# A change to a kernel

A Trainium2 kernel in raw Bass for eight cores. Each change is traced through the code before it is run; then its result is given, and at the end why.

## The reference

~~~python
import jax, jax.numpy as jnp
from jax import lax
D_MODEL = 1024
BATCH = 8
SEQ = 4096
DEPTH = 4
GRID_W = 64
CTX_LEN = 256
D_FF = 2752
N_MOD = 9
EPS = 1e-6
D_FOURIER = D_MODEL // 2
FOURIER_CH = 128
FOURIER_GROUPS = D_FOURIER // FOURIER_CH
D_SGU = D_MODEL // 2
SGU_CH = 128
SGU_GROUPS = D_SGU // SGU_CH
CHUNK = 128
HEAD_DIM = 128
N_HEADS = D_MODEL // HEAD_DIM
N_KV_HEADS = 2
GROUP = N_HEADS // N_KV_HEADS
ROPE_AXIS_DIM = HEAD_DIM // 2
ROPE_THETA = 10000.0
Q_BLOCK = 128
def rms_norm(x, g):
    xf = x.astype(jnp.float32)
    y = xf * lax.rsqrt(jnp.mean(jnp.square(xf), axis=-1, keepdims=True) + EPS)
    return (y * g.astype(jnp.float32)).astype(x.dtype)
def adaln(cvec, w_mod, b_mod):
    m = jax.nn.silu(cvec) @ w_mod + b_mod
    m = m.reshape(m.shape[0], 1, N_MOD, D_MODEL)
    return [m[:, :, i] for i in range(N_MOD)]
def modulated_norm(x, g, shift, scale):
    return rms_norm(x, g) * (1 + scale) + shift
def swiglu(h, w_gu, w_down):
    gate, up = jnp.split(h @ w_gu, 2, axis=-1)
    return (jax.nn.silu(gate) * up) @ w_down
def ffn_half_step(x, mods, g, w_gu, w_down):
    shift, scale, gate = mods
    return x + 0.5 * gate * swiglu(modulated_norm(x, g, shift, scale), w_gu, w_down)
def fourier_mix(a):
    b_, n, _ = a.shape
    a4 = a.reshape(b_, n, FOURIER_GROUPS, FOURIER_CH).astype(jnp.float32)
    f = jnp.fft.fftn(a4, axes=(1, 3), norm="ortho").real
    return f.reshape(b_, n, D_FOURIER).astype(a.dtype)
def chunk_sgu(u, v, g_v, w_s, b_s):
    b_, n, _ = v.shape
    vh = rms_norm(v.reshape(b_, n, SGU_GROUPS, SGU_CH), g_v)
    vc = vh.reshape(b_, n // CHUNK, CHUNK, SGU_GROUPS, SGU_CH)
    mixed = jnp.einsum('hpq,bcqhd->bcphd', w_s, vc) + b_s.T[None, None, :, :, None]
    return u * mixed.reshape(b_, n, D_SGU)
def fourier_sgu_mixer(h, w_in, g_v, w_s, b_s, w_out):
    a, uv = jnp.split(h @ w_in, [D_FOURIER], axis=-1)
    u, v = jnp.split(jax.nn.gelu(uv), 2, axis=-1)
    out = jnp.concatenate([fourier_mix(a), chunk_sgu(u, v, g_v, w_s, b_s)], axis=-1)
    return out @ w_out
def axial_angles(rows):
    row = jnp.repeat(jnp.arange(rows, dtype=jnp.float32), GRID_W)
    col = jnp.tile(jnp.arange(GRID_W, dtype=jnp.float32), rows)
    inv_freq = ROPE_THETA ** (-jnp.arange(0, ROPE_AXIS_DIM, 2, dtype=jnp.float32) / ROPE_AXIS_DIM)
    return row[:, None] * inv_freq, col[:, None] * inv_freq
def rotate(x, ang):
    full = jnp.concatenate([ang, ang], axis=-1)[:, None, :]
    cos = jnp.cos(full).astype(x.dtype)
    sin = jnp.sin(full).astype(x.dtype)
    x1, x2 = jnp.split(x, 2, axis=-1)
    return x * cos + jnp.concatenate([-x2, x1], axis=-1) * sin
def axial_rope(x, ang_row, ang_col):
    xr, xc = jnp.split(x, 2, axis=-1)
    return jnp.concatenate([rotate(xr, ang_row), rotate(xc, ang_col)], axis=-1)
def project_kv(kv, g_k):
    b_, n, _ = kv.shape
    k, v = jnp.split(kv, 2, axis=-1)
    k = rms_norm(k.reshape(b_, n, N_KV_HEADS, HEAD_DIM), g_k)
    return k, v.reshape(b_, n, N_KV_HEADS, HEAD_DIM)
def project_q(q, g_q):
    b_, n, _ = q.shape
    return rms_norm(q.reshape(b_, n, N_HEADS, HEAD_DIM), g_q)
def gqa_attend(q, k, v):
    b_, nq = q.shape[:2]
    qg = q.reshape(b_, nq, N_KV_HEADS, GROUP, HEAD_DIM)
    s = jnp.einsum('bqkgd,bskd->bkgqs', qg, k, preferred_element_type=jnp.float32) * (HEAD_DIM ** -0.5)
    p = jax.nn.softmax(s, axis=-1).astype(v.dtype)
    o = jnp.einsum('bkgqs,bskd->bqkgd', p, v)
    return o.reshape(b_, nq, N_HEADS * HEAD_DIM)
def blocked_attention(q, k_all, v_all):
    b_, n = q.shape[:2]
    n_blk = n // Q_BLOCK
    qb = jnp.moveaxis(q.reshape(b_, n_blk, Q_BLOCK, N_HEADS, HEAD_DIM), 1, 0)
    o = lax.map(lambda qblk: gqa_attend(qblk, k_all, v_all), qb)
    return jnp.moveaxis(o, 0, 1).reshape(b_, n, N_HEADS * HEAD_DIM)
def setup_inputs(seed: int = 0) -> dict:
    key = jax.random.key(seed)
    ks = jax.random.split(key, 24)
    n_even = (DEPTH + 1) // 2
    n_odd = DEPTH // 2
    def nrm(k, shape, fan_in, s=1.0):
        return s * jax.random.normal(k, shape, jnp.float32) * (fan_in ** -0.5)
    def gain(k, shape):
        return 1.0 + 0.05 * jax.random.normal(k, shape, jnp.float32)
    return {
        "x": jax.random.normal(ks[0], (BATCH, SEQ, D_MODEL), jnp.float32),
        "c": jax.random.normal(ks[1], (BATCH, D_MODEL), jnp.float32),
        "ctx": jax.random.normal(ks[2], (BATCH, CTX_LEN, D_MODEL), jnp.float32),
        "c_ctx": jax.random.normal(ks[3], (D_MODEL,), jnp.float32),
        "w_mod": nrm(ks[4], (DEPTH, D_MODEL, N_MOD * D_MODEL), D_MODEL, 0.5),
        "b_mod": 0.02 * jax.random.normal(ks[5], (DEPTH, N_MOD * D_MODEL), jnp.float32),
        "g_ffn1": gain(ks[6], (DEPTH, D_MODEL)),
        "w_ffn1_gu": nrm(ks[7], (DEPTH, D_MODEL, 2 * D_FF), D_MODEL),
        "w_ffn1_down": nrm(ks[8], (DEPTH, D_FF, D_MODEL), D_FF),
        "g_mix": gain(ks[9], (DEPTH, D_MODEL)),
        "g_ffn2": gain(ks[10], (DEPTH, D_MODEL)),
        "w_ffn2_gu": nrm(ks[11], (DEPTH, D_MODEL, 2 * D_FF), D_MODEL),
        "w_ffn2_down": nrm(ks[12], (DEPTH, D_FF, D_MODEL), D_FF),
        "g_final": gain(ks[13], (D_MODEL,)),
        "w_in_ab": nrm(ks[14], (n_even, D_MODEL, D_FOURIER + 2 * D_SGU), D_MODEL),
        "g_v": gain(ks[15], (n_even, SGU_GROUPS, SGU_CH)),
        "w_s": nrm(ks[16], (n_even, SGU_GROUPS, CHUNK, CHUNK), CHUNK, 0.5),
        "b_s": 1.0 + 0.02 * jax.random.normal(ks[17], (n_even, SGU_GROUPS, CHUNK), jnp.float32),
        "w_out_ab": nrm(ks[18], (n_even, D_FOURIER + D_SGU, D_MODEL), D_FOURIER + D_SGU),
        "w_qkv": nrm(ks[19], (n_odd, D_MODEL, (N_HEADS + 2 * N_KV_HEADS) * HEAD_DIM), D_MODEL),
        "g_q": gain(ks[20], (n_odd, HEAD_DIM)),
        "g_k": gain(ks[21], (n_odd, HEAD_DIM)),
        "w_o": nrm(ks[22], (n_odd, N_HEADS * HEAD_DIM, D_MODEL), N_HEADS * HEAD_DIM),
    }
def reference(x, c, ctx, c_ctx, w_mod, b_mod, g_ffn1, w_ffn1_gu, w_ffn1_down, g_mix,
              g_ffn2, w_ffn2_gu, w_ffn2_down, g_final, w_in_ab, g_v, w_s, b_s, w_out_ab,
              w_qkv, g_q, g_k, w_o):
    n_tok = x.shape[1]
    ROWS = n_tok // GRID_W
    ang_row, ang_col = axial_angles(ROWS)
    q_cols = N_HEADS * HEAD_DIM
    for l in range(DEPTH):
        last = l == DEPTH - 1
        even = l % 2 == 0
        j = l // 2
        mx = adaln(c, w_mod[l], b_mod[l])
        mc = adaln(c_ctx[None], w_mod[l], b_mod[l])
        ctx_live = (not last) or (not even)
        x = ffn_half_step(x, mx[0:3], g_ffn1[l], w_ffn1_gu[l], w_ffn1_down[l])
        if ctx_live:
            ctx = ffn_half_step(ctx, mc[0:3], g_ffn1[l], w_ffn1_gu[l], w_ffn1_down[l])
        hx = modulated_norm(x, g_mix[l], mx[3], mx[4])
        if even:
            out_x = fourier_sgu_mixer(hx, w_in_ab[j], g_v[j], w_s[j], b_s[j], w_out_ab[j])
            if not last:
                hc = modulated_norm(ctx, g_mix[l], mc[3], mc[4])
                out_c = fourier_sgu_mixer(hc, w_in_ab[j], g_v[j], w_s[j], b_s[j], w_out_ab[j])
        else:
            hc = modulated_norm(ctx, g_mix[l], mc[3], mc[4])
            qkv_x = hx @ w_qkv[j]
            q_x = axial_rope(project_q(qkv_x[..., :q_cols], g_q[j]), ang_row, ang_col)
            k_x, v_x = project_kv(qkv_x[..., q_cols:], g_k[j])
            k_x = axial_rope(k_x, ang_row, ang_col)
            if last:
                k_c, v_c = project_kv(hc @ w_qkv[j][:, q_cols:], g_k[j])
            else:
                qkv_c = hc @ w_qkv[j]
                k_c, v_c = project_kv(qkv_c[..., q_cols:], g_k[j])
                q_c = project_q(qkv_c[..., :q_cols], g_q[j])
                out_c = gqa_attend(q_c, k_c, v_c) @ w_o[j]
            k_all = jnp.concatenate([k_x, k_c], axis=1)
            v_all = jnp.concatenate([v_x, v_c], axis=1)
            out_x = blocked_attention(q_x, k_all, v_all) @ w_o[j]
        x = x + mx[5] * out_x
        x = ffn_half_step(x, mx[6:9], g_ffn2[l], w_ffn2_gu[l], w_ffn2_down[l])
        if not last:
            ctx = ctx + mc[5] * out_c
            ctx = ffn_half_step(ctx, mc[6:9], g_ffn2[l], w_ffn2_gu[l], w_ffn2_down[l])
    return rms_norm(x, g_final)
~~~

## The kernel

This version passes the check below. Parts that the changes do not touch are left out, as marked.

~~~python
import numpy as np
from contextlib import ExitStack
import ml_dtypes
import concourse.bass as bass
import concourse.mybir as mybir
from concourse.bass_utils import run_bass_kernel_spmd
F32 = mybir.dt.float32
BF16 = mybir.dt.bfloat16
AF = mybir.ActivationFunctionType
ALU = mybir.AluOpType
AX = mybir.AxisListType
D = 1024
# ... lines 13 to 15 left out
KC = 8
# ... lines 17 to 19 left out
HD = 128
NH = 8
NKV = 2
class Res:
    __slots__ = ("w", "r")
    def __init__(self):
        self.w = None
        self.r = {}
def mkres(n):
    return [Res() for _ in range(n)]
# ... lines 30 to 33 left out
class Prog:
    def __init__(self, nc, es):
        self.nc = nc
        self.es = es
        self.eng = {}
        for name, e in (("pe", nc.tensor), ("act", nc.scalar), ("dve", nc.vector),
                        ("pool", nc.gpsimd), ("sp", nc.sync)):
            sem = es.enter_context(nc.semaphore("s_" + name))
            self.eng[name] = dict(e=e, sem=sem, cnt=0, seen={})
# ... lines 43 to 45 left out
    def chan(self, kind="sp"):
        lst = self.ch_kind.setdefault(kind, [])
        idx = self.ch_kidx.get(kind, 0)
        if idx == len(lst):
            sem = self.es.enter_context(self.nc.semaphore("c%s%d" % (kind, idx)))
            c = Chan(sem)
            lst.append(c)
            self.pool_ch.append(c)
        self.ch_kidx[kind] = idx + 1
        return lst[idx]
# ... lines 56 to 65 left out
    def _deps(self, en, reads, writes):
        evs = {}
        def add(ev):
# ... lines 69 to 73 left out
        for r in reads:
            add(r.w)
        for r in writes:
            add(r.w)
            for ev in r.r.values():
                add(ev)
# ... lines 80 to 89 left out
    def op(self, en, fn, reads=(), writes=()):
        self._deps(en, reads, writes)
        E = self.eng[en]
        ins = fn(E["e"])
        E["cnt"] += 1
        ins.then_inc(E["sem"], 1)
        ev = (E["sem"], E["cnt"], en)
        self._commit(ev, reads, writes)
        return ev
    def dma(self, en, ch, out, in_, reads=(), writes=()):
        self._deps(en, reads, writes)
        E = self.eng[en]
        ins = E["e"].dma_start(out=out, in_=in_)
        ch.cnt += 16
        ins.then_inc(ch.sem, 16)
        ev = (ch.sem, ch.cnt, None)
        self._commit(ev, reads, writes)
        return ev
    def barrier(self):
        sp = self.eng["sp"]
        for name, E in self.eng.items():
            if name != "sp" and E["cnt"] > 0:
                self._wait("sp", (E["sem"], E["cnt"], name))
        for c in self.pool_ch:
            if c.cnt:
                self._wait("sp", (c.sem, c.cnt, None))
        sp["cnt"] += 1
        sp["e"].sem_inc(sp["sem"], 1)
        ev = (sp["sem"], sp["cnt"], "sp")
        for name in self.eng:
            if name != "sp":
# ... lines 121 to 129 left out
class Seq:
    def __init__(self, ap, T, s, nt):
        self.ap = ap
        self.T = T
        self.s = s
        self.nt = nt
        self.ntiles = T // nt
        self.res = mkres(self.ntiles)
    def tile_ap(self, i, c0=0, c1=KC):
        return self.ap[c0 * 128:c1 * 128, i * self.nt:(i + 1) * self.nt].rearrange(
            "(k p) t -> p k t", p=128)
_UID = [0]
SKIP = set()
def sb(es, nc, name, shape, dt):
    _UID[0] += 1
    return es.enter_context(nc.sbuf_tensor("%s_%d" % (name, _UID[0]), shape, dt))
def prologue(P, g):
    nc = P.nc
    L = g.L
    R_c = Res()
    P.op("dve", lambda e: e.memset(g.ones_dm[:, :], 1.0 / D), writes=[R_c])
# ... lines 151 to 157 stand in the diff
    P.dma("sp", ch, g.dftc_f[:, :, :], g.d_dftc.rearrange("a p n -> p a n"), writes=[R_c])
    P.op("dve", lambda e: e.tensor_copy(out=g.rotm[:, :], in_=g.rotm_f[:, :]), reads=[R_c], writes=[R_c])
    P.op("dve", lambda e: e.tensor_copy(out=g.dftc[:, :, :], in_=g.dftc_f[:, :, :]), reads=[R_c], writes=[R_c])
    with ExitStack() as es:
        crow = sb(es, nc, "crow", [1, 2, D], F32)
        grow = sb(es, nc, "grow", [1, 3 * L + 1, D], F32)
        qkrow = sb(es, nc, "qkrow", [1, 4, HD], F32)
        brow = sb(es, nc, "brow", [1, NMOD * D], F32)
        R_brow = Res()
        ch_b = P.chan()
        sc = sb(es, nc, "sc", [128, KC, 2], F32)
        NP = 9
        PW = NMOD * D // NP
        wm = [sb(es, nc, "wm%d" % i, [128, KC, PW], BF16) for i in range(2)]
        scb = sb(es, nc, "scb", [128, KC, 2], BF16)
        R_rows = Res()
        ch2 = P.chan()
        P.dma("sp", ch2, crow[0:1, 0, :], g.d_c[0:1, :], writes=[R_rows])
        P.dma("sp", ch2, crow[0:1, 1, :], g.d_cctx[0:1, :], writes=[R_rows])
        for n, dt_ in enumerate((g.d_gffn1, g.d_gmix, g.d_gffn2)):
            P.dma("sp", ch2, grow[0:1, n * L:(n + 1) * L, :], dt_[0:1, :, :], writes=[R_rows])
        P.dma("sp", ch2, grow[0:1, 3 * L, :], g.d_gfinal[0:1, :], writes=[R_rows])
        n_odd = max(L // 2, 1)
        P.op("dve", lambda e: e.memset(qkrow[0:1, :, :], 1.0), writes=[R_rows])
        P.dma("sp", ch2, qkrow[0:1, 0:n_odd, :], g.d_gq[0:1, :, :], writes=[R_rows])
        P.dma("sp", ch2, qkrow[0:1, 2:2 + n_odd, :], g.d_gk[0:1, :, :], writes=[R_rows])
        ps = g.ps
        Rp = g.Rps
        for k in range(KC):
            for s in range(2):
                P.op("pe", lambda e, k=k, s=s: e.matmul(ps[0][:, 2 * k + s:2 * k + s + 1],
                                                       lhsT=crow[0:1, s, k * 128:(k + 1) * 128],
                                                       rhs=g.one11[0:1, 0:1], start=True, stop=True),
                     reads=[R_rows, R_c], writes=[Rp[0]])
        R_sc = Res()
# ... lines 193 to 196 left out
        for n in range(ng):
            for k in range(KC):
                P.op("pe", lambda e, n=n, k=k: e.matmul(ps[1][:, n * KC + k:n * KC + k + 1],
                                                       lhsT=grow[0:1, n, k * 128:(k + 1) * 128],
                                                       rhs=g.one11[0:1, 0:1], start=True, stop=True),
                     reads=[R_rows, R_c], writes=[Rp[1]])
        for n in range(4):
            P.op("pe", lambda e, n=n: e.matmul(ps[1][:, ng * KC + n:ng * KC + n + 1],
                                               lhsT=qkrow[0:1, n, :], rhs=g.one11[0:1, 0:1],
                                               start=True, stop=True),
                 reads=[R_rows, R_c], writes=[Rp[1]])
        P.op("dve", lambda e: e.tensor_copy(out=g.gT[:, :, :].rearrange("p n k -> p (n k)"),
                                            in_=ps[1][:, 0:ng * KC]), reads=[Rp[1]], writes=[g.R_mods])
        P.op("dve", lambda e: e.tensor_copy(out=g.gqk[:, 0:4], in_=ps[1][:, ng * KC:ng * KC + 4]),
             reads=[Rp[1]], writes=[g.R_mods])
        P.op("dve", lambda e: e.tensor_scalar(out=g.gqk[:, 4:6], in0=g.gqk[:, 0:2], scalar1=float(HD) ** -0.5,
                                              scalar2=None, op0=ALU.mult), reads=[g.R_mods], writes=[g.R_mods])
        R_wm = mkres(2)
        chw = [P.chan("pool"), P.chan("pool")]
        pi = 0
        for l in range(L):
            P.dma("sp", ch_b, brow[0:1, :], g.d_bmod[0:1, l, :], writes=[R_brow])
            for pc in range(NP):
                slot = pi % 2
                P.dma("pool", chw[slot], wm[slot][:, :, :],
                      g.d_wmod[l, :, pc * PW:(pc + 1) * PW].rearrange("(k p) n -> p k n", p=128),
                      writes=[R_wm[slot]])
                bank = 2 + slot
                for cc in range(PW // 128):
                    gc = pc * (PW // 128) + cc
                    for k in range(KC):
                        P.op("pe", lambda e, k=k, cc=cc, slot=slot, bank=bank: e.matmul(
                            ps[bank][:, 2 * cc:2 * cc + 2], lhsT=wm[slot][:, k, cc * 128:(cc + 1) * 128],
                            rhs=scb[:, k, :], start=(k == 0), stop=False),
                            reads=[R_wm[slot], R_sc], writes=[Rp[bank]])
                    P.op("pe", lambda e, cc=cc, gc=gc, l=l, bank=bank: e.matmul(
                        ps[bank][:, 2 * cc:2 * cc + 2], lhsT=brow[0:1, gc * 128:(gc + 1) * 128],
                        rhs=g.one11[0:1, 0:2], start=False, stop=True),
                        reads=[R_brow, R_c], writes=[Rp[bank]])
                nch = PW // 128
                P.op("dve", lambda e, l=l, pc=pc, bank=bank, nch=nch: e.tensor_copy(
                    out=g.mods[:, l, pc * nch:(pc + 1) * nch, :].rearrange("p c s -> p (c s)"),
                    in_=ps[bank][:, 0:2 * nch]), reads=[Rp[bank]], writes=[g.R_mods])
                pi += 1
        for l in range(L):
            for n in range(3):
                sh_i, sc_i, gt_i = 3 * n, 3 * n + 1, 3 * n + 2
                P.op("dve", lambda e, l=l, n=n, sc_i=sc_i: e.tensor_scalar(
                    out=g.GS[:, l, n, :, :], in0=g.mods[:, l, sc_i * KC:(sc_i + 1) * KC, :], scalar1=1.0,
                    scalar2=None, op0=ALU.add), reads=[g.R_mods], writes=[g.R_mods])
                P.op("dve", lambda e, l=l, n=n: e.tensor_tensor(
                    out=g.GS[:, l, n, :, :], in0=g.GS[:, l, n, :, :],
                    in1=g.gT[:, n * L + l, :].unsqueeze(2).broadcast_to([128, KC, 2]), op=ALU.mult),
                    reads=[g.R_mods], writes=[g.R_mods])
                P.op("dve", lambda e, l=l, n=n, gt_i=gt_i: e.tensor_scalar(
                    out=g.GT[:, l, n, :, :], in0=g.mods[:, l, gt_i * KC:(gt_i + 1) * KC, :],
                    scalar1=(1.0 if n == 1 else 0.5), scalar2=None, op0=ALU.mult),
                    reads=[g.R_mods], writes=[g.R_mods])
# ... lines 255 to 258 left out
def to_feature_major(P, g, src, seq):
    nc = P.nc
    with ExitStack() as es:
        xin = [sb(es, nc, "xin%d" % i, [128, D], F32) for i in range(3)]
        xo = [sb(es, nc, "xo%d" % i, [128, KC, 512], F32) for i in range(2)]
        R_in = mkres(3)
        R_o = mkres(2)
        ch_in = [P.chan() for _ in range(3)]
        ch_o = [P.chan() for _ in range(2)]
        nq = seq.nt // 128
        cnt = 0
        for i in range(seq.ntiles):
            so = i % 2
            for q in range(nq):
# ... lines 273 to 275 left out
                P.dma("sp", ch_in[si], xin[si][:, :], src[r0:r0 + 128, :], writes=[R_in[si]])
# ... lines 277 to 288 left out
            P.dma("sp", ch_o[so], seq.tile_ap(i), xo[so][:, :, :seq.nt], reads=[R_o[so]], writes=[seq.res[i]])
# ... lines 290 to 325 left out
def final_phase(P, g, seq, dst):
    nc = P.nc
    L = g.L
    with ExitStack() as es:
        xt = [sb(es, nc, "fxt%d" % i, [128, KC, 512], F32) for i in range(2)]
        R_x = [mkres(KC) for _ in range(2)]
# ... lines 332 to 342 left out
        nt = seq.nt
        oc = 0
        for i in range(seq.ntiles):
# ... lines 346 to 348 left out
            P.dma("sp", ch_x[sx], xt[sx][:, :, :nt], seq.tile_ap(i), reads=[seq.res[i]], writes=R_x[sx])
# ... lines 350 to 354 left out
            for qq in range(nt // 256):
                so = oc % 2
# ... lines 357 to 378 left out
def ffn_phase(P, g, jobs):
# ... lines 380 to 390 left out
    for jb, (l_, n_, _, _, supers) in enumerate(jobs):
# ... lines 392 to 398 left out
    NS = len(sup_idx)
    with ExitStack() as es:
# ... lines 401 to 403 left out
        xt = [sb(es, nc, "f_xt%d" % i, [128, KC, 512], F32) for i in range(3)]
# ... lines 405 to 409 left out
        R_x = [mkres(KC) for _ in range(3)]
# ... lines 411 to 414 left out
        ch_st = [P.chan() for _ in range(3)]
# ... lines 416 to 418 left out
        def load_group(jb, gidx, slot):
            l_, n_, d_wgu, d_wdown, _ = jobs[jb]
# ... lines 421 to 426 left out
        def load_wdown(jb, qs=(0, 1, 2, 3)):
            l_, n_, d_wgu, d_wdown, _ = jobs[jb]
# ... lines 429 to 434 left out
        def load(t):
            seq, ti, jj, jb = tiles[t]
            s3 = t % 3
            P.dma("sp", ch_x[s3], xt[s3][:, :, :seq.nt], seq.tile_ap(ti), reads=[seq.res[ti]], writes=R_x[s3])
        def norm(t):
            seq, ti, jj, jb = tiles[t]
            s3 = t % 3
            emit_modnorm(P, g, jobs[jb][0], jobs[jb][1], seq.s, xt[s3], R_x[s3], seq.nt, hT, jj * 512, R_h[jj], W)
        def store(t):
            seq, ti, jj, jb = tiles[t]
            s3 = t % 3
            P.dma("sp", ch_st[s3], seq.tile_ap(ti), xt[s3][:, :, :seq.nt], reads=R_x[s3], writes=[seq.res[ti]])
        def phaseA(t, slot, a0, a1):
            seq, ti, jj, jb = tiles[t]
# ... lines 449 to 471 left out
        def phaseB(t, hook=None):
            seq, ti, jj, jb = tiles[t]
# ... lines 474 to 477 left out
            for dch in range(KC):
                ob = 5 + (st["ocnt"] % 2)
# ... lines 480 to 498 left out
        for si, (jb, ids) in enumerate(sup_idx):
            nxt = sup_idx[si + 1][1] if si + 1 < NS else []
            for gidx in range(NG):
                slot = st["gi"] % 2
# ... lines 503 to 542 left out
def even_mixer(P, g, l, seqs):
    nc = P.nc
    j = l // 2
    with ExitStack() as es:
# ... lines 547 to 566 left out
        for seq in seqs:
            T = seq.T
            nt = seq.nt
            ntk = T // 128
            with ExitStack() as es2:
# ... lines 572 to 575 left out
                with ExitStack() as es3:
# ... lines 577 to 598 left out
                        P.dma("sp", ch_x1, xt1[:, :, :nt], seq.tile_ap(ti), reads=[seq.res[ti]], writes=R_x1)
# ... lines 600 to 667 left out
                    pend = None
                    cc = 0
                    for ti in range(seq.ntiles):
                        m1_u(ti)
                        for q in range(nq):
# ... lines 673 to 677 left out
                            else:
                                if pend is not None:
                                    m1_sgu(*pend)
                                pend = (ti, q, c)
# ... lines 682 to 687 left out
                with ExitStack() as es3:
                    xt = [sb(es3, nc, "e_xt%d" % i, [128, KC, 512], F32) for i in range(2)]
                    R_x = [mkres(KC) for _ in range(2)]
                    ch_x = [P.chan(), P.chan()]
                    ch_st = [P.chan(), P.chan()]
# ... lines 693 to 706 left out
                    for b in range(nblk):
                        sx = b % 2
                        P.dma("sp", ch_x[sx], xt[sx][:, :, :NB], seq.tile_ap(b), reads=[seq.res[b]], writes=R_x[sx])
# ... lines 710 to 731 left out
                        for dch in range(KC):
                            ob = 4 + dch % 2
# ... lines 734 to 743 left out
                            P.op("dve", lambda e, ob=ob, dch=dch, sx=sx: e.scalar_tensor_tensor(
                                out=xt[sx][:, dch, :NB], in0=g.ps[ob][:, :NB], scalar=g.GT[:, l, 1, dch, seq.s:seq.s + 1],
                                in1=xt[sx][:, dch, :NB], op0=ALU.mult, op1=ALU.add),
                                reads=[g.Rps[ob], R_x[sx][dch], g.R_mods], writes=[R_x[sx][dch]])
                        P.dma("sp", ch_st[sx], seq.tile_ap(b), xt[sx][:, :, :NB], reads=R_x[sx], writes=[seq.res[b]])
                P.barrier()
def odd_mixer(P, g, l, seqx, seqc, last):
    nc = P.nc
    j = l // 2
    T = seqx.T
    TK = T + TC
    nkt = TK // 128
    ntx = seqx.ntiles
    with ExitStack() as es:
        kT = sb(es, nc, "o_kT", [128, NKV, TK], BF16)
        vtok = sb(es, nc, "o_v", [128, nkt, NKV * HD], BF16)
        qT = sb(es, nc, "o_qT", [128, NH, TK], BF16)
        R_k = [mkres(ntx + 1) for _ in range(NKV)]
        R_v = mkres(nkt)
        R_q = [mkres(ntx + 1) for _ in range(NH)]
        with ExitStack() as es2:
            wqkv = sb(es2, nc, "o_wqkv", [128, KC, 1536], BF16)
            R_wq = Res()
            chw = P.chan("pool")
            P.dma("pool", chw, wqkv[:, :, :], g.d_wqkv[j, :, :].rearrange("(k p) n -> p k n", p=128), writes=[R_wq])
            xt = sb(es2, nc, "o_xt", [128, KC, 512], F32)
            R_x = mkres(KC)
            ch_x = P.chan()
            hT = sb(es2, nc, "o_hT", [128, KC, 512], BF16)
            R_h = mkres(KC)
            W = alloc_norm_work(es2, nc, 0)
            cs_t = [sb(es2, nc, "o_cs%d" % i, [128, 2, 512], F32) for i in range(2)]
            R_cs = mkres(2)
            ch_cs = [P.chan(), P.chan()]
            t1f = [sb(es2, nc, "o_t1f%d" % i, [128, 512], F32) for i in range(2)]
            t1b = [sb(es2, nc, "o_t1b%d" % i, [128, 512], BF16) for i in range(2)]
            hsq = [sb(es2, nc, "o_hsq%d" % i, [128, 512], BF16) for i in range(2)]
            hsd = [sb(es2, nc, "o_hsd%d" % i, [128, 512], F32) for i in range(2)]
            hrs = [sb(es2, nc, "o_hrs%d" % i, [128, 512], F32) for i in range(2)]
            ta = [sb(es2, nc, "o_ta%d" % i, [128, 512], F32) for i in range(2)]
            tb = [sb(es2, nc, "o_tb%d" % i, [128, 512], F32) for i in range(2)]
            R_t1f, R_t1b, R_hsq, R_hsd, R_hrs, R_ta, R_tb = (mkres(2) for _ in range(7))
            state = dict(hc=0)
            def head_proj(wc0, nt):
                hs = state["hc"] % 2
                state["hc"] += 1
# ... lines 790 to 795 left out
            def head_finish(gcol, hs, nt, rope, sx, dst_ap, Rdst):
# ... lines 797 to 799 left out
                P.op("act", lambda e: e.activation(out=t1f[hs][:, :nt], in_=g.ps[bank][:, :nt], func=AF.Identity,
                                                   scale=g.gqk[:, gcol:gcol + 1]),
                     reads=[g.Rps[bank], g.R_mods], writes=[R_t1f[hs]])
                if rope:
                    P.op("act", lambda e: e.activation(out=t1b[hs][:, :nt], in_=g.ps[bank][:, :nt], func=AF.Identity,
                                                       scale=g.gqk[:, gcol:gcol + 1]),
                         reads=[g.Rps[bank], g.R_mods], writes=[R_t1b[hs]])
# ... lines 807 to 813 left out
                P.op("act", lambda e: e.activation(out=hsd[hs][:, :nt], in_=g.ps[sbank][:, :nt], func=AF.Ln,
                                                   bias=g.eps_t[:, 0:1], scale=1.0),
                     reads=[g.Rps[sbank]], writes=[R_hsd[hs]])
                P.op("act", lambda e: e.activation(out=hrs[hs][:, :nt], in_=hsd[hs][:, :nt], func=AF.Exp, scale=-0.5),
                     reads=[R_hsd[hs]], writes=[R_hrs[hs]])
                if rope:
                    P.op("pool", lambda e: e.tensor_tensor(out=ta[hs][:, :nt], in0=t1f[hs][:, :nt],
                                                           in1=cs_t[sx][:, 0, :nt], op=ALU.mult),
                         reads=[R_t1f[hs], R_cs[sx]], writes=[R_ta[hs]])
                    P.op("dve", lambda e: e.tensor_tensor(out=tb[hs][:, :nt], in0=g.ps[rbank][:, :nt],
                                                          in1=cs_t[sx][:, 1, :nt], op=ALU.mult),
                         reads=[g.Rps[rbank], R_cs[sx]], writes=[R_tb[hs]])
                    P.op("pool", lambda e: e.tensor_tensor(out=ta[hs][:, :nt], in0=ta[hs][:, :nt], in1=tb[hs][:, :nt],
                                                           op=ALU.add), reads=[R_ta[hs], R_tb[hs]], writes=[R_ta[hs]])
                    P.op("dve", lambda e: e.tensor_tensor(out=dst_ap, in0=ta[hs][:, :nt], in1=hrs[hs][:, :nt],
                                                          op=ALU.mult), reads=[R_ta[hs], R_hrs[hs]], writes=[Rdst])
                else:
                    P.op("dve", lambda e: e.tensor_tensor(out=dst_ap, in0=t1f[hs][:, :nt], in1=hrs[hs][:, :nt],
                                                          op=ALU.mult), reads=[R_t1f[hs], R_hrs[hs]], writes=[Rdst])
            tiles = [(seqx, ti) for ti in range(ntx)] + [(seqc, 0)]
            for idx, (seq, ti) in enumerate(tiles):
                nt = seq.nt
                sx = idx % 2
                col0 = ti * nt if seq.s == 0 else T
                rope = seq.s == 0
                P.dma("sp", ch_x, xt[:, :, :nt], seq.tile_ap(ti), reads=[seq.res[ti]], writes=R_x)
                if rope:
                    P.dma("sp", ch_cs[sx], cs_t[sx][:, :, :nt],
                          g.d_rope[:, :, col0:col0 + nt].rearrange("a p n -> p a n"), writes=[R_cs[sx]])
                emit_modnorm(P, g, l, 1, seq.s, xt, R_x, nt, hT, 0, R_h, W)
                for q in range(nt // 128):
                    tk = col0 // 128 + q
# ... lines 846 to 849 left out
                    P.op("act", lambda e, tk=tk: e.copy(out=vtok[:, tk, :], in_=g.ps[1][:, 0:256]),
                         reads=[g.Rps[1]], writes=[R_v[tk]])
                hl = [(1024 + h * 128, 2 + j, kT[:, h, col0:col0 + nt], R_k[h][idx]) for h in range(NKV)]
                if not (last and seq.s == 1):
                    hl += [(h * 128, 4 + j, qT[:, h, col0:col0 + nt], R_q[h][idx]) for h in range(NH)]
                hs_next = head_proj(hl[0][0], nt)
                for hi, (wc0, gcol, dst_ap, Rdst) in enumerate(hl):
                    hs = hs_next
                    if hi + 1 < len(hl):
                        hs_next = head_proj(hl[hi + 1][0], nt)
                    head_finish(gcol, hs, nt, rope, sx, dst_ap, Rdst)
        P.barrier()
        with ExitStack() as es2:
            wo = sb(es2, nc, "o_wo", [128, KC, D], BF16)
            R_wo = Res()
            chw_o = P.chan("pool")
            P.dma("pool", chw_o, wo[:, :, :], g.d_wo[j, :, :].rearrange("(k p) n -> p k n", p=128), writes=[R_wo])
            xt = [sb(es2, nc, "o_xt%d" % i, [128, KC, 512], F32) for i in range(2)]
# ... lines 868 to 989 stand in the diff
    g = G()
    g.L = L
    n_even = (L + 1) // 2
    n_odd = max(L // 2, 1)
    def din(name, shape, dt=F32):
        return nc.dram_tensor(name, shape, dt, kind="ExternalInput").ap()
    g.d_x = din("x", [T, D])
    g.d_ctx = din("ctx", [TC, D])
    g.d_c = din("c", [1, D])
    g.d_cctx = din("c_ctx", [1, D])
    g.d_wmod = din("w_mod", [L, D, NMOD * D])
    g.d_bmod = din("b_mod", [1, L, NMOD * D])
    g.d_gffn1 = din("g_ffn1", [1, L, D])
# ... lines 1003 to 1015 left out
    g.d_gq = din("g_q", [1, n_odd, HD])
    g.d_gk = din("g_k", [1, n_odd, HD])
    g.d_wo = din("w_o", [n_odd, D, D])
    g.d_ident = din("k_ident", [128, 128])
    g.d_rot = din("k_rot", [128, 128])
    g.d_dftc = din("k_dftc", [2, 128, 128])
    g.d_dftx = din("k_dftx", [2, T, T], BF16)
    g.d_dftctx = din("k_dftctx", [2, TC, TC], BF16)
    g.d_rope = din("k_rope", [2, 128, T])
    y = nc.dram_tensor("y", [T, D], F32, kind="ExternalOutput").ap()
    xT = nc.dram_tensor("xT_scr", [D, T], F32).ap()
    cT = nc.dram_tensor("cT_scr", [D, TC], F32).ap()
    if debug_stream:
        dbg_x = nc.dram_tensor("dbg_x", [D, T], F32, kind="ExternalOutput").ap()
# ... lines 1030 to 1036 stand in the diff
        g.ones_dm = sb(es, nc, "ones_dm", [128, 128], BF16)
# ... lines 1038 to 1044 stand in the diff
        g.rotm = sb(es, nc, "rotm", [128, 128], BF16)
        g.dftc_f = sb(es, nc, "dftc_f", [128, 2, 128], F32)
        g.dftc = sb(es, nc, "dftc", [128, 2, 128], BF16)
        g.mods = sb(es, nc, "mods", [128, L, NMOD * KC, 2], F32)
        g.gT = sb(es, nc, "gT", [128, 3 * L + 1, KC], F32)
        g.gqk = sb(es, nc, "gqk", [128, 8], F32)
        g.GS = sb(es, nc, "GS", [128, L, 3, KC, 2], F32)
        g.GT = sb(es, nc, "GT", [128, L, 3, KC, 2], F32)
        P.op("dve", lambda e: e.memset(g.eps_t[:, :], EPS), writes=[g.R_mods])
        seqx = Seq(xT, T, 0, 512)
        seqc = Seq(cT, TC, 1, 256)
        prologue(P, g)
        to_feature_major(P, g, g.d_x, seqx)
        to_feature_major(P, g, g.d_ctx, seqc)
        ffn_phase(P, g, [(0, 0, g.d_wgu1, g.d_wd1, make_supers(seqx, seqc))])
        for l in range(L):
            last = l == L - 1
            even = l % 2 == 0
            if even:
                if "even" not in SKIP:
                    even_mixer(P, g, l, [seqx] if (last or "evenctx" in SKIP) else [seqx, seqc])
            else:
                if "odd" not in SKIP:
                    odd_mixer(P, g, l, seqx, seqc, last)
            jobs = [(l, 2, g.d_wgu2, g.d_wd2, make_supers(seqx, None if last else seqc))]
            if not last:
                jobs.append((l + 1, 0, g.d_wgu1, g.d_wd1, make_supers(seqx, seqc)))
            ffn_phase(P, g, jobs)
        if debug_stream:
            chd = P.chan()
            P.dma("sp", chd, dbg_x[:, :], xT[:, :], reads=seqx.res, writes=[g.R_out])
            P.dma("sp", chd, dbg_c[:, :], cT[:, :], reads=seqc.res, writes=[g.R_out])
        final_phase(P, g, seqx, y)
    return nc
def host_constants(T):
# ... lines 1080 to 1083 left out
    for base in (0, 64):
        for jj in range(32):
            rot[base + jj + 32, base + jj] = -1.0
            rot[base + jj, base + jj + 32] = 1.0
    k["k_rot"] = rot
    def dft(n, scale):
        idx = np.arange(n, dtype=np.int64)
        m = (idx[:, None] * idx[None, :]) % n
        ang = 2.0 * np.pi * m.astype(np.float64) / n
# ... lines 1093 to 1095 left out
    cx, sx = dft(T, T ** -0.5)
# ... lines 1097 to 1100 left out
    rows = T // GRID_W
# ... lines 1102 to 1107 left out
    k["k_rope"] = np.stack([np.cos(full).T, np.sin(full).T]).astype(np.float32)
    return k
_CACHE = {}
def make_in_maps(inputs, T, L, B):
# ... lines 1112 to 1142 left out
    shared.update(host_constants(T))
# ... lines 1144 to 1147 left out
    for b in range(B):
        m = dict(shared)
# ... lines 1150 to 1152 left out
        maps.append(m)
    return maps
def kernel(**inputs):
    x = np.asarray(inputs["x"])
    B, T, _ = x.shape
    L = 4
    key = (T, L)
    if key not in _CACHE:
        _CACHE[key] = build_program(T, L)
    nc = _CACHE[key]
    maps = make_in_maps(inputs, T, L, B)
    res = run_bass_kernel_spmd(nc, maps, core_ids=list(range(B)))
    out = np.stack([np.asarray(res.results[b]["y"], dtype=np.float32) for b in range(B)], axis=0)
    return out
~~~

## The check

Each version is built for the chip and then run in the instruction-level simulator with its race detector on. The run must end, and the outputs must be finite and agree with the reference within bounds. A version can fail by a data race, a semaphore race, a deadlock, NaN or inf, wrong values, a read of memory that it has not written, or a refusal by the build. The simulator fills memory that was never written with NaN and refuses most reads of bytes that still belong to an earlier tile.

## Change 1, to the kernel above

~~~diff
--- before.py
+++ after.py
@@ -151,7 +151,9 @@
     P.op("dve", lambda e: e.memset(g.ones_hd[:, :], 1.0 / HD), writes=[R_c])
     P.op("dve", lambda e: e.memset(g.ones_1[:, :], 1.0), writes=[R_c])
     P.op("dve", lambda e: e.memset(g.one11[:, :], 1.0), writes=[R_c])
-    P.op("dve", lambda e: e.memset(g.ones_f[:, :], 1.0), writes=[R_c])
+    P.op("dve", lambda e: e.memset(g.ones_b[:, :], 1.0), writes=[R_c])
+    P.op("dve", lambda e: e.memset(g.ones_q[:, :], 0.0), writes=[R_c])
+    P.op("dve", lambda e: e.memset(g.ones_q[:, 0:1], 1.0), writes=[R_c])
     ch = P.chan()
     P.dma("sp", ch, g.ident[:, :], g.d_ident[:, :], writes=[R_c])
     P.dma("sp", ch, g.rotm_f[:, :], g.d_rot[:, :], writes=[R_c])
@@ -868,122 +870,181 @@
             R_x = [mkres(KC) for _ in range(2)]
             ch_x = [P.chan(), P.chan()]
             ch_st = [P.chan(), P.chan()]
-            pT = [sb(es2, nc, "o_pT%d" % i, [128, 2, 512], BF16) for i in range(3)]
-            R_p = [mkres(2) for _ in range(3)]
+            NPT = 6
+            pT = [sb(es2, nc, "o_pT%d" % i, [128, 2, 512], BF16) for i in range(NPT)]
+            R_p = mkres(NPT)
             acc = [sb(es2, nc, "o_acc%d" % i, [128, 2, 512], F32) for i in range(2)]
             R_acc = mkres(2)
+            tot = sb(es2, nc, "o_tot", [128, 512], F32)
+            thi = sb(es2, nc, "o_thi", [128, 512], BF16)
+            tlo = sb(es2, nc, "o_tlo", [128, 512], BF16)
+            R_tot, R_thi, R_tlo = Res(), Res(), Res()
             oT = [sb(es2, nc, "o_oT%d" % i, [128, NH, 512], BF16) for i in range(2)]
             R_o = [mkres(NH) for _ in range(2)]
             lden = sb(es2, nc, "o_lden", [128, 512], F32)
             rden = sb(es2, nc, "o_rden", [128, 512], F32)
             R_lden, R_rden = Res(), Res()
-            state = dict(pc=0, hcnt=0)
-            pend_head = []
-            pend_proj = []
             qtiles = [(seqx, ti) for ti in range(ntx)] + ([] if last else [(seqc, 0)])
-            if "oddA2" in SKIP:
-                qtiles = []
+            DEN = 7
+            PROJ = 0
             def load_x(idx):
                 seq, ti = qtiles[idx]
                 sx = idx % 2
                 P.dma("sp", ch_x[sx], xt[sx][:, :, :seq.nt], seq.tile_ap(ti), reads=[seq.res[ti]], writes=R_x[sx])
-            def finish_head(h, a, nt, obank, dbank, so):
-                P.op("dve", lambda e: e.tensor_tensor(out=acc[a][:, 0, :nt], in0=acc[a][:, 0, :nt], in1=acc[a][:, 1, :nt],
-                                                      op=ALU.add), reads=[R_acc[a]], writes=[R_acc[a]])
-                P.op("pe", lambda e: e.matmul(g.ps[dbank][:, :nt], lhsT=g.ones_f[:, :], rhs=acc[a][:, 0, :nt],
-                                              start=True, stop=True), reads=[R_acc[a]], writes=[g.Rps[dbank]])
-                P.op("act", lambda e: e.activation(out=lden[:, :nt], in_=g.ps[dbank][:, :nt], func=AF.Ln),
-                     reads=[g.Rps[dbank]], writes=[R_lden])
+            steps = []
+            for idx, (seq, ti) in enumerate(qtiles):
+                kts = list(range(nkt)) if seq.s == 0 else list(range(T // 128, nkt))
+                npair = len(kts) // 2
+                npe = 6 if npair > 6 else 0
+                for h in range(NH):
+                    for pi in range(npair):
+                        steps.append((idx, h, pi, npair, npe, kts[2 * pi], kts[2 * pi + 1]))
+            def kres(kt):
+                return (kt * 128 // seqx.nt) if kt * 128 < T else ntx
+            def sbanks(s):
+                b0 = 1 + 2 * (s % 2)
+                return b0, b0 + 1
+            def emit_scores(s):
+                idx, h, pi, npair, npe, ka, kb = steps[s]
+                seq, ti = qtiles[idx]
+                nt = seq.nt
+                kvh = h // (NH // NKV)
+                col0 = ti * nt if seq.s == 0 else T
+                qidx = ti if seq.s == 0 else ntx
+                for bank, kt in zip(sbanks(s), (ka, kb)):
+                    P.op("pe", lambda e: e.matmul(
+                        g.ps[bank][:, :nt], lhsT=kT[:, kvh, kt * 128:(kt + 1) * 128], rhs=qT[:, h, col0:col0 + nt],
+                        start=True, stop=True), reads=[R_k[kvh][kres(kt)], R_q[h][qidx]], writes=[g.Rps[bank]])
+            def emit_exp(s):
+                nt = qtiles[steps[s][0]][0].nt
+                b0, b1 = sbanks(s)
+                P.op("act", lambda e: e.activation(out=pT[s % NPT][:, :, :nt], in_=g.psum[:, b0:b1 + 1, :nt], func=AF.Exp),
+                     reads=[g.Rps[b0], g.Rps[b1]], writes=[R_p[s % NPT]])
+            def emit_pv(s, hc):
+                idx, h, pi, npair, npe, ka, kb = steps[s]
+                nt = qtiles[idx][0].nt
+                kvh = h // (NH // NKV)
+                ob = 5 + hc % 2
+                for half, kt in enumerate((ka, kb)):
+                    P.op("pe", lambda e: e.matmul(
+                        g.ps[ob][:, :nt], lhsT=vtok[:, kt, kvh * 128:(kvh + 1) * 128], rhs=pT[s % NPT][:, half, :nt],
+                        start=(pi == 0 and half == 0), stop=(pi == npair - 1 and half == 1)),
+                        reads=[R_v[kt], R_p[s % NPT]], writes=[g.Rps[ob]])
+            def emit_acc(s, hc):
+                idx, h, pi, npair, npe, ka, kb = steps[s]
+                nt = qtiles[idx][0].nt
+                a = hc % 2
+                if pi == 0:
+                    P.op("dve", lambda e: e.tensor_copy(out=acc[a][:, :, :nt], in_=pT[s % NPT][:, :, :nt]),
+                         reads=[R_p[s % NPT]], writes=[R_acc[a]])
+                else:
+                    P.op("dve", lambda e: e.tensor_tensor(out=acc[a][:, :, :nt], in0=acc[a][:, :, :nt],
+                                                          in1=pT[s % NPT][:, :, :nt], op=ALU.add),
+                         reads=[R_p[s % NPT], R_acc[a]], writes=[R_acc[a]])
+            def emit_den(s):
+                idx, h, pi, npair, npe, ka, kb = steps[s]
+                nt = qtiles[idx][0].nt
+                first = npair - npe
+                for ss, pp in ((s - 1, pi - 1), (s, pi)):
+                    for half in range(2):
+                        gq = ((pp - first) % 2) * 2 + half
+                        P.op("pe", lambda e: e.matmul(
+                            g.ps[DEN][32 * gq:32 * gq + 32, :nt], lhsT=g.ones_q[:, :], rhs=pT[ss % NPT][:, half, :nt],
+                            start=(pp < first + 2), stop=(pp >= npair - 2)),
+                            reads=[R_p[ss % NPT]], writes=[g.Rps[DEN]])
+            def finish_head(hc, idx, h, npe):
+                nt = qtiles[idx][0].nt
+                a = hc % 2
+                ob = 5 + hc % 2
+                so = idx % 2
+                P.op("dve", lambda e: e.tensor_tensor(out=tot[:, :nt], in0=acc[a][:, 0, :nt], in1=acc[a][:, 1, :nt],
+                                                      op=ALU.add), reads=[R_acc[a]], writes=[R_tot])
+                if npe:
+                    P.op("dve", lambda e: e.tensor_tensor(out=tot[:, :nt], in0=g.ps[DEN][:, :nt], in1=tot[:, :nt],
+                                                          op=ALU.add), reads=[R_tot, g.Rps[DEN]], writes=[R_tot])
+                P.op("dve", lambda e: e.tensor_copy(out=thi[:, :nt], in_=tot[:, :nt]), reads=[R_tot], writes=[R_thi])
+                P.op("dve", lambda e: e.tensor_tensor(out=tlo[:, :nt], in0=tot[:, :nt], in1=thi[:, :nt], op=ALU.subtract),
+                     reads=[R_tot, R_thi], writes=[R_tlo])
+            def finish_head2(hc, idx, h):
+                nt = qtiles[idx][0].nt
+                ob = 5 + hc % 2
+                so = idx % 2
+                P.op("pe", lambda e: e.matmul(g.ps[DEN][:, :nt], lhsT=g.ones_b[:, :], rhs=thi[:, :nt],
+                                              start=True, stop=False), reads=[R_thi], writes=[g.Rps[DEN]])
+                P.op("pe", lambda e: e.matmul(g.ps[DEN][:, :nt], lhsT=g.ones_b[:, :], rhs=tlo[:, :nt],
+                                              start=False, stop=True), reads=[R_tlo], writes=[g.Rps[DEN]])
+                P.op("act", lambda e: e.activation(out=lden[:, :nt], in_=g.ps[DEN][:, :nt], func=AF.Ln),
+                     reads=[g.Rps[DEN]], writes=[R_lden])
                 P.op("act", lambda e: e.activation(out=rden[:, :nt], in_=lden[:, :nt], func=AF.Exp, scale=-1.0),
                      reads=[R_lden], writes=[R_rden])
-                P.op("dve", lambda e: e.tensor_tensor(out=oT[so][:, h, :nt], in0=g.ps[obank][:, :nt], in1=rden[:, :nt],
-                                                      op=ALU.mult), reads=[g.Rps[obank], R_rden], writes=[R_o[so][h]])
-            def out_proj(idx):
+                P.op("dve", lambda e: e.tensor_tensor(out=oT[so][:, h, :nt], in0=g.ps[ob][:, :nt], in1=rden[:, :nt],
+                                                      op=ALU.mult), reads=[g.Rps[ob], R_rden], writes=[R_o[so][h]])
+            def proj_mm(idx, dch, k0, k1):
+                seq, ti = qtiles[idx]
+                nt = seq.nt
+                so = idx % 2
+                for k in range(k0, k1):
+                    P.op("pe", lambda e: e.matmul(
+                        g.ps[PROJ][:, :nt], lhsT=wo[:, k, dch * 128:(dch + 1) * 128], rhs=oT[so][:, k, :nt],
+                        start=(k == 0), stop=(k == KC - 1)), reads=[R_wo, R_o[so][k]], writes=[g.Rps[PROJ]])
+            def proj_out(idx, dch):
                 seq, ti = qtiles[idx]
                 nt = seq.nt
                 sx = idx % 2
-                so = idx % 2
+                P.op("dve", lambda e: e.scalar_tensor_tensor(
+                    out=xt[sx][:, dch, :nt], in0=g.ps[PROJ][:, :nt], scalar=g.GT[:, l, 1, dch, seq.s:seq.s + 1],
+                    in1=xt[sx][:, dch, :nt], op0=ALU.mult, op1=ALU.add),
+                    reads=[g.Rps[PROJ], R_x[sx][dch], g.R_mods], writes=[R_x[sx][dch]])
+                if dch == KC - 1:
+                    P.dma("sp", ch_st[sx], seq.tile_ap(ti), xt[sx][:, :, :nt], reads=R_x[sx], writes=[seq.res[ti]])
+                    if idx + 2 < len(qtiles):
+                        load_x(idx + 2)
+            pend = []
+            def proj_thunks(idx):
                 for dch in range(KC):
-                    ob = 0 if dch % 2 == 0 else 7
-                    for k in range(KC):
-                        P.op("pe", lambda e, k=k: e.matmul(
-                            g.ps[ob][:, :nt], lhsT=wo[:, k, dch * 128:(dch + 1) * 128], rhs=oT[so][:, k, :nt],
-                            start=(k == 0), stop=(k == KC - 1)), reads=[R_wo, R_o[so][k]], writes=[g.Rps[ob]])
-                    P.op("dve", lambda e: e.scalar_tensor_tensor(
-                        out=xt[sx][:, dch, :nt], in0=g.ps[ob][:, :nt], scalar=g.GT[:, l, 1, dch, seq.s:seq.s + 1],
-                        in1=xt[sx][:, dch, :nt], op0=ALU.mult, op1=ALU.add),
-                        reads=[g.Rps[ob], R_x[sx][dch], g.R_mods], writes=[R_x[sx][dch]])
-                P.dma("sp", ch_st[sx], seq.tile_ap(ti), xt[sx][:, :, :nt], reads=R_x[sx], writes=[seq.res[ti]])
-            if qtiles:
-                load_x(0)
-            for idx, (seq, ti) in enumerate(qtiles):
-                nt = seq.nt
-                so = idx % 2
-                col0 = ti * nt if seq.s == 0 else T
-                qidx = ti if seq.s == 0 else ntx
-                next_loaded = False
-                ktiles = list(range(nkt)) if seq.s == 0 else list(range(T // 128, nkt))
-                nk = len(ktiles)
-                for h in range(NH):
-                    kvh = h // (NH // NKV)
-                    hc = state["hcnt"]
-                    state["hcnt"] += 1
-                    obank, dbank = 4 + hc % 2, 6
-                    a = hc % 2
-                    base = state["pc"]
-                    def emit_scores(ki):
-                        kt = ktiles[ki]
-                        gk = base + ki
-                        sb_ = 1 + gk % 3
-                        kidx = (kt * 128 // seqx.nt) if kt * 128 < T else ntx
-                        P.op("pe", lambda e: e.matmul(
-                            g.ps[sb_][:, :nt], lhsT=kT[:, kvh, kt * 128:(kt + 1) * 128], rhs=qT[:, h, col0:col0 + nt],
-                            start=True, stop=True), reads=[R_k[kvh][kidx], R_q[h][qidx]], writes=[g.Rps[sb_]])
-                    emit_scores(0)
-                    if nk > 1:
-                        emit_scores(1)
-                    for ki, kt in enumerate(ktiles):
-                        gk = base + ki
-                        sb_ = 1 + gk % 3
-                        slot, half = (gk // 2) % 3, gk % 2
-                        if ki + 2 < nk:
-                            emit_scores(ki + 2)
-                        P.op("act", lambda e: e.activation(out=pT[slot][:, half, :nt], in_=g.ps[sb_][:, :nt], func=AF.Exp),
-                             reads=[g.Rps[sb_]], writes=[R_p[slot][half]])
-                        P.op("pe", lambda e: e.matmul(
-                            g.ps[obank][:, :nt], lhsT=vtok[:, kt, kvh * 128:(kvh + 1) * 128], rhs=pT[slot][:, half, :nt],
-                            start=(ki == 0), stop=(ki == nk - 1)), reads=[R_v[kt], R_p[slot][half]], writes=[g.Rps[obank]])
-                        if half == 1:
-                            if ki == 1:
-                                P.op("dve", lambda e: e.tensor_copy(out=acc[a][:, :, :nt], in_=pT[slot][:, :, :nt]),
-                                     reads=R_p[slot], writes=[R_acc[a]])
-                            else:
-                                P.op("dve", lambda e: e.tensor_tensor(out=acc[a][:, :, :nt], in0=acc[a][:, :, :nt],
-                                                                      in1=pT[slot][:, :, :nt], op=ALU.add),
-                                     reads=R_p[slot] + [R_acc[a]], writes=[R_acc[a]])
-                        if ki == 5:
-                            while pend_head:
-                                finish_head(*pend_head.pop(0))
-                        if ki == 11 and h == 0:
-                            while pend_proj:
-                                out_proj(pend_proj.pop(0))
-                            if idx + 1 < len(qtiles):
-                                load_x(idx + 1)
-                                next_loaded = True
-                    state["pc"] += nk
-                    pend_head.append((h, a, nt, obank, dbank, so))
-                    if nk <= 5:
-                        while pend_head:
-                            finish_head(*pend_head.pop(0))
-                while pend_proj:
-                    out_proj(pend_proj.pop(0))
-                if idx + 1 < len(qtiles) and not next_loaded:
-                    load_x(idx + 1)
-                pend_proj.append(idx)
-            while pend_head:
-                finish_head(*pend_head.pop(0))
-            while pend_proj:
-                out_proj(pend_proj.pop(0))
+                    pend.append(lambda dch=dch: proj_mm(idx, dch, 0, 3))
+                    pend.append(lambda dch=dch: proj_mm(idx, dch, 3, 6))
+                    pend.append(lambda dch=dch: (proj_mm(idx, dch, 6, 8), proj_out(idx, dch)))
+            load_x(0)
+            load_x(1)
+            NS = len(steps)
+            emit_scores(0)
+            emit_scores(1)
+            hc = -1
+            fin = []
+            for s in range(NS):
+                idx, h, pi, npair, npe, ka, kb = steps[s]
+                if pi == 0:
+                    hc += 1
+                emit_exp(s)
+                if s + 2 < NS:
+                    emit_scores(s + 2)
+                emit_pv(s, hc)
+                if pi < npair - npe:
+                    emit_acc(s, hc)
+                elif (pi - (npair - npe)) % 2 == 1:
+                    emit_den(s)
+                while fin and fin[0][0] <= s:
+                    fin.pop(0)[1]()
+                if pend and (npair < 6 or pi >= 4):
+                    if pi % 3 == 1 or len(pend) > 4 * (NH - h) or npair < 6:
+                        pend.pop(0)()
+                if pi == npair - 1:
+                    finish_head(hc, idx, h, npe)
+                    lag = 2 if npair > 6 else 0
+                    fin.append((s + lag, lambda hc=hc, idx=idx, h=h: finish_head2(hc, idx, h)))
+                    if npair <= 6:
+                        while fin:
+                            fin.pop(0)[1]()
+                    if h == NH - 1:
+                        fin.append((s + lag, lambda idx=idx: proj_thunks(idx)))
+                if npair <= 6 and h == NH - 1 and pi == npair - 1:
+                    while fin:
+                        fin.pop(0)[1]()
+            while fin:
+                fin.pop(0)[1]()
+            while pend:
+                pend.pop(0)()
         P.barrier()
 def build_program(T, L=4, debug_stream=False):
     nc = bass.Bass("TRN2", target_bir_lowering=False)
@@ -1030,7 +1091,8 @@
         dbg_c = nc.dram_tensor("dbg_c", [D, TC], F32, kind="ExternalOutput").ap()
     with ExitStack() as es:
         P = Prog(nc, es)
-        g.ps = [es.enter_context(nc.psum_tensor("ps%d" % i, [128, 512], F32)) for i in range(8)]
+        g.psum = es.enter_context(nc.psum_tensor("ps", [128, 8, 512], F32))
+        g.ps = [g.psum[:, i, :] for i in range(8)]
         g.Rps = mkres(8)
         g.R_out = Res()
         g.R_mods = Res()
@@ -1038,7 +1100,8 @@
         g.ones_hd = sb(es, nc, "ones_hd", [128, 128], BF16)
         g.ones_1 = sb(es, nc, "ones_1", [128, 128], BF16)
         g.one11 = sb(es, nc, "one11", [1, 2], F32)
-        g.ones_f = sb(es, nc, "ones_f", [128, 128], F32)
+        g.ones_b = sb(es, nc, "ones_b", [128, 128], BF16)
+        g.ones_q = sb(es, nc, "ones_q", [128, 32], BF16)
         g.eps_t = sb(es, nc, "eps_t", [128, 1], F32)
         g.ident = sb(es, nc, "ident", [128, 128], F32)
         g.rotm_f = sb(es, nc, "rotm_f", [128, 128], F32)
~~~

### Trace

1. The diff, in order.
   - Prologue: the memset of `ones_f` goes. `ones_b` is set to all 1, and `ones_q` to 0 with column 0 then set to 1.
   - Odd mixer buffers: `pT` goes from 3 to 6 slots with one Res each. `tot`, `thi`, `tlo` are added, single copies.
   - Banks: scores use 1,2 or 3,4; PV uses 5 or 6; DEN is 7; PROJ is 0.
   - Schedule: a flat list `steps`, a deferred list `fin` and a projection list `pend`. `load_x(0)` and `load_x(1)` come first.
   - Build: one PSUM tensor [128,8,512] with `g.ps` as slices; `ones_b` [128,128] and `ones_q` [128,32], both bf16.

2. New constants. All three memsets run on DVE with `writes=[R_c]`. The attention part stands after the `P.barrier()` that closes the QKV part, so PE reads them after they are written. No printed use of `ones_f` remains in the changed code. Closed.

3. Space in the attention part, bytes per partition.
   - kT 2·4352·2 = 17408, vtok 34·256·2 = 17408, qT 8·4352·2 = 69632: together 104448.
   - wo 16384, xt 32768, pT 6·2048 = 12288, acc 8192, tot+thi+tlo 4096, oT 16384, lden+rden 4096: together 94208.
   - Globals: the four 256-byte ones tensors 1024, ones_q 64, ident and rotm_f 1024, rotm 256, dftc_f and dftc 1536, mods 2304, gT 416, GS and GT 1536, small ones about 50: near 8210.
   - The sum is about 206870. The Trainium skill's SBUF page gives about 208 KiB usable, 212992. About 6 KB remain, so it fits.

4. PSUM. Eight banks of 2 KiB fill 16 KiB. `emit_exp` reads `g.psum[:, b0:b1 + 1, :nt]`, two whole banks, on ACT; the Trainium skill's advanced details page says one instruction may read several banks. Both banks' Res are in its reads, and `emit_scores(s + 2)` on the same banks has both in its writes, so PE waits for the exp. Each matmul stays in one bank. Closed.

5. Six pT slots. Step s writes slot s%6. At s=12, slot 0 was last read by PV, by acc, or by a den matmul issued no later than step 7. Those are all readers in R_p, and the write of step 12 collects them. `emit_den` at s reads slots s-1 and s, neither yet rewritten. Closed.

6. DEN accumulation, T=4096: nkt=34, npair=17, npe=6, first=11.
   - At pi=12, pairs 11 and 12 go out: gq 0,1 then 2,3, all with start, since pp < 13.
   - pi=14 issues pairs 13,14 with start=False. pi=16 issues 15,16 with stop.
   - Do the four starts clear each other? They name partitions 0, 32, 64, 96. The Trainium skill's PSUM page states that the clear covers the bank in the written quadrants only, so each quadrant keeps its own sum.
   - `ones_q` is zero except column 0, so one partition of each quadrant holds the key sum and the other 31 hold zero. Adding DEN to the per-partition acc and summing over partitions counts every pair once. The acc covers pi 0..10.
   - The DVE read of all 128 partitions finds them all written.

7. DEN reuse. After pi=16, `finish_head` reads DEN on DVE with Rps[7] in reads. `finish_head2` at lag 2, next head pi=1, rewrites DEN. The next den group begins at pi=12, after the Ln read. Between two x heads the values of `thi` and `tlo` also survive: written at pi=16, read at pi=1 of the next head, next written at its pi=16. Arithmetic hi plus lo is sound. DVE operands are legal, with at most one PSUM input each.

8. Projection. Last head of an x tile at step s: `proj_thunks` is run at s+2, after `finish_head2`. 24 thunks; pops at pi=4,7,10,13,16 give 5 per head, 40 per tile. They finish before tile idx+2 writes the same oT slot, and xt is reloaded only after the store is issued, with R_x ordering it. Bank 0's group is split over thunks, but no other matmul of this part touches bank 0. Closed.

9. `load_x(1)`: for the last layer qtiles has 8 entries, for layer 1 it has 9. Closed at T=4096.

10. The passage from x tiles to the context tile, layer 1, where `last` is False. qtiles[8] is seqc with kts = [32, 33], so npair=1 and npe=0. Can the lag of 2 straddle it?
   - Let s be the last step of idx 7, h 7: 8·8·17 − 1 = 1087. `finish_head` writes `thi`, `tlo` for that head. fin = [(1089, finish_head2 of idx 7 h 7), (1089, proj_thunks 7)].
   - Step 1088 is idx 8, h 0, pi 0. hc rises from 63 to 64. PV goes to bank 5, acc to slot 0. `while fin and fin[0][0] <= s` tests 1089 <= 1088: false, nothing popped.
   - Then `pi == npair - 1` holds, and `finish_head(hc, idx, h, npe)` runs first. It writes `tot`, `thi[:, :256]` and `tlo[:, :256]` with the sums of the context head.
   - Only then does `if npair <= 6: while fin: fin.pop(0)[1]()` run `finish_head2(63, 7, 7)`. Its matmuls read `thi[:, :512]` and `tlo[:, :512]`, whose first 256 columns now hold the context head's partial sums.
   
   The Res tracking orders the DVE writes before these PE reads, so there is no race. It simply enforces the wrong order. The old accumulator was per head (`acc[a]`), and the new `thi`/`tlo` are single copies.

11. Size of the effect. For x tokens 3584 to 3839, head 7, the numerator in bank 6 sums over 4352 keys while the denominator sums over 256 keys of other queries. The quotient is about 17 times too large. v carries a part common to all tokens from the modulation shift, which does not average out, so the error in those rows is many times the correct head output. It enters x through `w_o` and the gate, and layer 2's Fourier mix along tokens spreads it. The values stay finite, since the 256-key sums are positive and Ln is defined.

12. The rest of the context heads. Each `finish_head` is followed at once by its own `finish_head2`, so heads 0 to 7 of seqc are right. Bank 5/6 alternation keeps the numerator of head 63 safe. Layer 3 has no context tile, so the fault does not recur there.

13. Weighing. Space, banks, quadrant starts and semaphore order hold on the printed lines. The one fault is certain on every schedule, because it lies in emission order: `thi`/`tlo` overwritten at the x to context transition of layer 1. At T=4096 the forecast is finite but wrong values in the output. The remaining doubt is whether the check's bounds or a smaller length (npair at most 6, so no lag) hide it.

Verdict before the run: it gives wrong values (chance of passing: 12 in 100).

### Result

The version gave wrong values.

~~~text
output 0 (8, 4096, 1024): relative error 1.192e-01 (under 2e-2 is asked for); farthest at (1, 3646, 640): 4.916277885437012 for -1.6598140001296997
~~~

## Trying a fix

Step 10 found it, and step 11 its rows: the farthest error, 4.916 for -1.660 at (1, 3646, 640), lies in tokens 3584 to 3839. A repair can emit the pending `finish_head2` before `finish_head` rewrites `thi` and `tlo`; draining `fin` there needs no further buffer.

~~~diff
--- before.py
+++ after.py
@@ -1031,4 +1031,6 @@
                         pend.pop(0)()
                 if pi == npair - 1:
+                    while fin:
+                        fin.pop(0)[1]()
                     finish_head(hc, idx, h, npe)
                     lag = 2 if npair > 6 else 0
~~~

At step 1088 the drain emits `finish_head2` of head 63 and queues its projection, and only then does the context head write `thi` and `tlo`. Between x heads `fin` is already empty at pi=16, so nothing moves there. Bank 6 still holds head 63, while head 64 uses bank 5 and the other `oT` slot. No space is added. The remaining risk is a smaller numerical fault hidden under the first, for instance in the DEN sums. Chance of passing: 93 in 100.

The patched version passed the check.

The run confirms the emission order as the fault: this drain alone was added and the values came within bounds; it was not run on a chip. It cures: head 63's sums are read before `thi` and `tlo` are rewritten. No overlap is given up: the failing version also issued this deferred half at step 1088, only after the write instead of before it. The DEN sums, the remaining risk in the forecast, passed unchanged.

## Why change 1 failed

The rule comes from the code: the Res tracking keeps operations on one Res, at least one of them a write, in the order in which they are emitted. It orders the write of `thi` and `tlo` before the late matmuls, so no access is unordered and only the comparison objects. Before the change each head read its own `acc[a]`, and `finish_head` issued the sum, the matmul and the quotient together. A chip would run the failing version's instructions in the same enforced order and give wrong values too.

The trace in hindsight. Step 10 decided it, with the test 1089 <= 1088 false, and step 11 gave the token range. Recounted: 8·8·17 − 1 = 1087, 4352/256 = 17, buffers 104448 + 94208 plus about 8210 bytes. One statement is too wide: step 8 says that `proj_thunks` is run at s+2 for the last head of an x tile, but for tile 7 in layer 1 the drain of step 1088 runs it at s+1, in the failing version and in the patched version, and for tile 7 in layer 3 it runs after the loop, where no step s+2 exists; neither does harm. Step 12 says that each context head's `finish_head` is followed at once by its own `finish_head2`; for context head 0 in the failing version the deferred half of head 63 comes between them, and since it only reads `thi` and `tlo`, the context head's sums stay intact. Step 11's remark on a common part of v was a guess about size. The result settles the doubts of step 13: the length is 4096, so the lag is active, and the bounds did not hide the error. The pass of the patched version shows no second fault.

To carry over. When a change defers the reader of a single-copy buffer by a fixed number of steps, run the schedule by hand where the loop's trip count shrinks, and check that the deferred read is emitted before the next write of that buffer.
